# A change to a kernel

A Trainium2 kernel in Tile. Each change is traced through the code before it is run; then its result is given, and at the end why.

## The inputs

From the reference program:

~~~python
D_MODEL = 1024
BATCH = 1
SEQ = 512
DEPTH = 1
MIX_WIDTH = D_MODEL
CONV_WIDTH = MIX_WIDTH // 2
CONV_GROUPS = 8
CONV_K = 3
RET_WIDTH = MIX_WIDTH - CONV_WIDTH
RET_HEADS = 4
RET_HEAD_DIM = RET_WIDTH // RET_HEADS
RET_CHUNK = 128
ROPE_BASE = 10000.0
D_FF = 4 * D_MODEL
NORM_EPS = 1e-6
IN_COLS = 3 * CONV_WIDTH + 4 * RET_WIDTH
HEAD_DIM = 64
N_FOX_HEADS = 8
N_DSA_HEADS = 8
N_IDX_HEADS = 4
IDX_DIM = 64
TOPK_MAX = 256
Q_BLOCK = 128
N_BUCKETS = 32
MAX_DISTANCE = 128
D_FF_2 = 4 * D_MODEL
EPS = 1e-6
FOX_W = N_FOX_HEADS * HEAD_DIM
DSA_W = N_DSA_HEADS * HEAD_DIM
SPLIT_SIZES = [
    FOX_W, FOX_W, FOX_W,
    N_FOX_HEADS,
    DSA_W, DSA_W, DSA_W,
    N_IDX_HEADS * IDX_DIM,
    IDX_DIM,
    N_IDX_HEADS,
    D_MODEL, D_MODEL,
]
D_IN = int(sum(SPLIT_SIZES))
SPLIT_POINTS = [int(v) for v in np.cumsum(SPLIT_SIZES)[:-1]]
_drawn_inputs = setup_inputs
def setup_inputs(seed=0):
    out = dict(first_inputs(seed))
    for name, value in second_inputs(seed + 1).items():
        if name != "x":
            out[name + "_2"] = value
    return out
def setup_inputs(seed=0):
    import zlib
    import numpy as np
    out = dict(_drawn_inputs(seed))
    spreads = {}
    factors = {'ret_norm_g': 2.887,
     'g_norm1_2': 5.156,
     'b_forget_2': 7.234,
     'g_norm2_2': 3.928,
     'g_final_2': 2.906}
    for name, (base, spread) in spreads.items():
        noise = np.random.default_rng([zlib.crc32(name.encode()), seed]).standard_normal(out[name].shape)
        drawn = base * np.exp(spread * noise) if base else spread * noise
        out[name] = __import__('jax').numpy.asarray(drawn.astype(out[name].dtype))
    for name, factor in factors.items():
        out[name] = (out[name] * factor).astype(out[name].dtype)
    return out
~~~

## The kernel

This version passes the check below. Parts that the changes do not touch are left out, as marked.

~~~python
import numpy as np
import concourse.bass as bass
from concourse import mybir
F32 = mybir.dt.float32
F32R = mybir.dt.float32r
AF = mybir.ActivationFunctionType
OP = mybir.AluOpType
AX = mybir.AxisListType
S = 512
D = 1024
NT = S // 128
KT = D // 128
EPS = 1e-6
NEG = -1.0e30
LOWEST = -3.0e38
N_OUT = (1, S, D)
VECS = [("norm1_g", 8), ("conv_w", 12), ("conv_norm_g", 4), ("norm2_g", 8), ("final_norm_g", 8),
        ("g_norm1_2", 8), ("g_norm2_2", 8), ("b_ada_2", 48)]
VOFF, _o = {}, 0
for _n, _c in VECS:
    VOFF[_n] = _o
    _o += _c
NV = _o
def weight_groups():
    g = []
    def full(key, w, c0, n, r0=0):
        for j in range(n):
            g.append(((key, j), w, r0, 8, c0 + 256 * j, 256))
    full("rq", "w_in", 1536, 2)
# ... lines 30 to 36 left out
    for up, down in (((0, 1), 0), ((2,), 1), ((3,), 2), ((), 3)):
        for c in up:
            full("up%d" % c, "w_up", 1024 * c, 4)
        full("dn%d" % down, "w_down", 0, 4, 1024 * down)
    full("qi", "w_in_2", 3080, 1)
    for j in range(2):
# ... lines 43 to 55 left out
    for up, down in (((0, 1), 0), ((2,), 1), ((3,), 2), ((), 3)):
        for c in up:
            full("m%d" % c, "w_mlp1_2", 1024 * c, 4)
        for hf in range(2):
            for kk in range(2):
                g.append((("o%d" % down, 2 * hf + kk), "w_mlp2_2", 1024 * down + 512 * kk, 4, 512 * hf, 512))
    return g
GROUPS = weight_groups()
GIDX = {k[0]: j for j, k in enumerate(GROUPS)}
# ... lines 65 to 111 left out
def dap(ap, off, dims):
    return bass.AP(tensor=ap.tensor, offset=ap.offset + off, ap=dims)
class Kern:
    def __init__(self, nc, tc, I, out, dbg=None):
        self.nc, self.tc, self.I, self.out, self.dbg = nc, tc, I, out, dbg
        self.gdma, self.gsplit = {}, {}
        self.y, self.qkv, self.gates = {}, {}, {}
        self.pend = self.wait = None
    def S8(self, shape, dt=F32, name="s8t"):
        return self.s8.tile(shape, dt, tag="s8", name=name)
    def act(self, nk, dt, name):
        aps = []
        for t0 in range(0, nk, 4):
            t = self.S8([128, min(4, nk - t0), S], dt, name)
            aps += [t[:, j, :] for j in range(min(4, nk - t0))]
        return aps
    def W5(self, name, dt=F32, n=S):
        return self.wk.tile([128, n], dt, tag="w5", name=name)
    def X4(self, name, n=D):
        return self.wk.tile([128, n], F32, tag="x4", bufs=3, name=name)
    def P(self, tag, name):
        return self.ps.tile([128, S], F32, tag=tag, bufs={"M": 3, "A": 2, "B": 2, "C": 1}[tag], name=name)
    def small(self, n, name):
        return self.sm.tile([128, n], F32, tag="sm", name=name)
    def dump(self, name, aps):
        if self.dbg is None or name not in self.dbg:
            return
        for j, ap in enumerate(aps):
            self.nc.gpsimd.dma_start(self.dbg[name][j], ap if ap.dtype == F32 else ap.bitcast(F32))
    def col(self, name, j=0, n=1):
        o = VOFF[name] + j
        return self.V[:, o:o + n]
    def wdma(self, j):
        if j >= len(GROUPS) or j in self.gdma:
            return
        nk, ncol = GROUPS[j][3], GROUPS[j][5]
        if GROUPS[j][0] == ("qi", 0):
            raw = self.S8([128, nk, ncol], F32, "raw")
        else:
            raw = self.wp.tile([128, nk, ncol], F32, tag="raw", bufs=2, name="raw")
        self.nc.sync.dma_start(raw, self.I["wts"][j].rearrange("p (k c) -> p k c", k=nk))
        self.gdma[j] = raw
    def wsplit(self, j, part, parts=2, by_k=False):
        if j >= len(GROUPS):
            return
        nc = self.nc
        self.wdma(j)
        raw = self.gdma[j]
        nk, ncol = GROUPS[j][3], GROUPS[j][5]
        if j not in self.gsplit:
            if GROUPS[j][0] in (("qi", 0), ("m0", 0)):
                hi, lo = (self.S8([128, nk, ncol], F32R, "wqi") for _ in range(2))
            else:
                hi = self.wp.tile([128, nk, ncol], F32R, tag="whi", bufs=2, name="whi")
                lo = self.wp.tile([128, nk, ncol], F32R, tag="wlo", bufs=2, name="wlo")
            self.gsplit[j] = (hi, lo, set())
        hi, lo, done = self.gsplit[j]
        if part in done:
            return
        done.add(part)
        if by_k:
            ks = slice(part * nk // parts, (part + 1) * nk // parts)
            a, b, c = raw[:, ks, :], hi[:, ks, :], lo[:, ks, :]
        else:
            cs = slice(part * ncol // parts, (part + 1) * ncol // parts)
            a, b, c = raw[:, :, cs], hi[:, :, cs], lo[:, :, cs]
        nc.scalar.activation(b, a, AF.Copy)
        nc.vector.tensor_tensor(c, a, b.bitcast(F32), op=OP.subtract)
    def group(self, key):
        j = GIDX[key]
        for p in range(2):
            if j not in self.gsplit or len(self.gsplit[j][2]) < 2:
                self.wsplit(j, p)
        self.wdma(j + 1)
        return self.gsplit[j][0], self.gsplit[j][1]
    def mm3(self, ps, lh, ll, rh, rl, start, stop):
        mm = self.nc.tensor.matmul
        mm(ps, lh, rh, start=start, stop=False)
        mm(ps, lh, rl, start=False, stop=False)
        mm(ps, ll, rh, start=False, stop=stop)
    def tiles_T(self, cols, xh, xl, ts=slice(0, S), ks=None, part=(True, True), pss=None):
        nk = cols[0][0].shape[1]
        ks = list(range(nk)) if ks is None else ks
        n = ts.stop - ts.start
        if pss is None:
            pss = [self.P("M" if j < 3 else "C", "mmps")[:, :n] for j in range(len(cols))]
        for k in ks:
            for ps, (hi, lo, m) in zip(pss, cols):
                cs = slice(m * 128, (m + 1) * 128)
                self.mm3(ps, hi[:, k, cs], lo[:, k, cs], xh[k][:, ts], xl[k][:, ts],
                         part[0] and k == ks[0], part[1] and k == ks[-1])
        return pss
    def tile_N(self, ps, hi, lo, i, xh, xl, k0=0, nk=8, start=True, stop=True):
        mm = self.nc.tensor.matmul
        ts = slice(i * 128, (i + 1) * 128)
        for k in range(nk):
            mm(ps, xh[k0 + k][:, ts], hi[:, k, :], start=start and k == 0, stop=False)
            mm(ps, xl[k0 + k][:, ts], hi[:, k, :], start=False, stop=False)
            mm(ps, xh[k0 + k][:, ts], lo[:, k, :], start=False, stop=stop and k == nk - 1)
    def units_T(self, key, xh, xl, evac, m0=0):
        j = GIDX[key]
        nm = GROUPS[j][5] // 128
        def make(m):
            def mm():
                hi, lo = self.group(key)
                ps, = self.tiles_T([(hi, lo, m)], xh, xl)
                return lambda: evac(m0 + m, ps)
            return mm, [(j + 1, p) for p in range(2) if m == p * (nm // 2)], nm == 4
        return [make(m) for m in range(nm)]
    def units_N(self, key, xh, xl, evac):
        j = GIDX[key]
        def make(b):
            def mm():
                hi, lo = self.group(key)
                ps = self.P("M", "mmps")
                for t in range(2):
                    self.tile_N(ps[:, 256 * t:256 * t + 256], hi, lo, 2 * b + t, xh, xl)
                return lambda: evac(b, ps)
            return mm, [(j + 1, b)], False
        return [make(b) for b in range(2)]
    def later(self, f=None):
        if self.wait:
            self.wait()
        self.wait = f
    def flush(self):
        if self.pend:
            self.pend()
            self.pend = None
    def unit(self, u, front=None, fill=None, chain=None):
        if front:
            front()
        ev = u[0]()
# ... lines 244 to 255 left out
        self.pend = ev
    def rstd(self, dst, ss, n, width, bias=EPS):
        ms = self.small(width, "ms")
        if isinstance(bias, float):
            self.nc.vector.tensor_scalar(ms, ss, 1.0 / n, bias, op0=OP.mult, op1=OP.add)
        else:
            self.nc.vector.scalar_tensor_tensor(ms, ss, 1.0 / n, bias, op0=OP.mult, op1=OP.add)
        self.nc.gpsimd.tensor_tensor(dst, ms, self.mhalf[:, :width], op=OP.pow)
    def colsum(self, ps1, sq, i):
        self.nc.tensor.matmul(ps1, sq[:, i * 128:(i + 1) * 128], self.ones[:, 0:1], start=True, stop=True)
    def hilo(self, hi, lo, src, scale=None):
        nc = self.nc
        if scale is None:
            nc.scalar.activation(hi, src, AF.Copy)
            nc.vector.tensor_tensor(lo, src, hi.bitcast(F32), op=OP.subtract)
        else:
            nc.scalar.mul(hi, src, scale)
            nc.vector.scalar_tensor_tensor(lo, src, scale, hi.bitcast(F32), op0=OP.mult, op1=OP.subtract)
    def bcast_cols(self, cols, tag, name):
        ps = self.P(tag, name)
        for i in range(cols.shape[1]):
            self.nc.tensor.transpose(ps[:, i * 128:(i + 1) * 128], cols[:, i:i + 1].to_broadcast([128, 128]),
                                     self.ident)
        return ps[:, :128 * cols.shape[1]]
    def norm_apply(self, items):
        nc = self.nc
        last = None
        for hi, lo, src, g, rB, shift in items:
            t = self.W5("na")[:, :src.shape[1]]
            nc.vector.scalar_tensor_tensor(t, src, g, rB, op0=OP.mult, op1=OP.mult)
            nc.scalar.activation(hi, t, AF.Identity, bias=shift)
            if last:
                last()
            last = lambda t=t, hi=hi, lo=lo, shift=shift: nc.vector.scalar_tensor_tensor(
                lo, t, shift, hi.bitcast(F32), op0=OP.add, op1=OP.subtract)
        last()
    def start(self):
        nc, I, cp = self.nc, self.I, self.cp
        self.ones = cp.tile([128, 128], F32, name="ones")
        nc.vector.memset(self.ones, 1.0)
        self.mhalf = cp.tile([128, 16], F32, name="mhalf")
        nc.vector.memset(self.mhalf, -0.5)
        warm = self.small(1, "warm")
        nc.scalar.activation(warm, self.ones[:, 0:1], AF.Tanh)
        C = cp.tile([128, NV + 258], F32, name="C")
        nc.gpsimd.dma_start(C, I["consts"])
        self.V, self.ident = C[:, :NV], C[:, NV:NV + 128]
        self.mask, self.ind = C[:, NV + 128:NV + 256], C[:, NV + 256:NV + 258]
        self.ht = [self.S8([128, 4, S], F32, "hT") for _ in range(2)]
        self.h = [self.ht[k // 4][:, k % 4, :] for k in range(KT)]
        raw = self.wp.tile([128, 8, 256], F32, tag="raw", bufs=2, name="raw")
        w0 = I["wts"][0].rearrange("p (k c) -> p k c", k=8)
        for q in range(4):
            ks = slice(2 * q, 2 * q + 2)
            nc.sync.dma_start(self.ht[q // 2][:, 2 * (q % 2):2 * (q % 2) + 2, :], I["x_t"][:, ks, :])
            nc.sync.dma_start(raw[:, ks, :], w0[:, ks, :])
        self.gdma[0] = raw
        self.wdma(1)
        self.rope = self.S8([128, 2, S], F32, "rope")
        nc.gpsimd.dma_start(self.rope, I["k_rope"].rearrange("p (a s) -> p a s", a=2))
        ssq = self.W5("ssq1")
        uh, ul = self.act(KT, F32R, "uh"), self.act(KT, F32R, "ul")
        self.uh, self.ul = uh, ul
        pss = [self.P("M", "mmps") for _ in range(2)]
        for k in range(KT):
            if k % 2 == 0:
                self.wsplit(0, k // 2, 4, by_k=True)
                hi, lo = self.gsplit[0][:2]
            self.hilo(uh[k], ul[k], self.h[k], self.col("norm1_g", k))
            self.tiles_T([(hi, lo, 0), (hi, lo, 1)], uh, ul, ks=[k], part=(k == 0, k == 7), pss=pss)
            if k == 0:
                nc.scalar.activation(ssq, self.h[k], AF.Square)
            else:
                sq = self.W5("sq1")
                nc.scalar.activation(sq, self.h[k], AF.Square)
                nc.vector.tensor_tensor(ssq, sq, ssq, op=OP.add)
        for p in range(2):
            self.wsplit(1, p)
        self.wdma(2)
        self.ssq1 = ssq
        self.rs = cp.tile([128, 4], F32, name="rs1")
        self.rsh = cp.tile([128, 4], F32, name="rsh1")
        return pss
    def stats1(self):
        nc = self.nc
        ps = self.P("B", "st1")
        for i in range(NT):
            self.colsum(ps[:, i:i + 1], self.ssq1, i)
        self.rstd(self.rs, ps[:, 0:4], D, 4)
        nc.vector.tensor_scalar(self.rsh, self.rs, 0.5, None, op0=OP.mult)
    def spread_rstd1(self):
        nc = self.nc
        pb = self.bcast_cols(self.rs, "A", "rB")
        self.rB, self.rBB = self.W5("rB"), self.W5("rBB")
        for a in range(2):
            nc.vector.tensor_tensor(self.rope[:, a, :], pb, self.rope[:, a, :], op=OP.mult)
        nc.scalar.copy(self.rB, pb)
        nc.vector.tensor_tensor(self.rBB, self.rB, self.rB, op=OP.mult)
    def l1_inproj(self, pss0):
        nc = self.nc
        cosT, sinT = self.rope[:, 0, :], self.rope[:, 1, :]
        self.rq, self.rk = self.act(4, F32, "rq"), self.act(4, F32, "rk")
        self.rv = self.S8([128, NT, S], F32, "rv")
        self.G = self.S8([128, NT, S], F32, "G")
        self.yh, self.yl = self.act(8, F32R, "yh"), self.act(8, F32R, "yl")
        self.dec = self.S8([128, 4, S], F32, "dec")
        prod, cv = {}, {}
        rg = {}
        def late_loads():
            nc.gpsimd.dma_start(self.dec, self.I["k_dec"].rearrange("p (h s) -> p h s", h=4))
            rg["b"] = self.W5("rgb")
            nc.gpsimd.dma_start(rg["b"], dap(self.I["ret_norm_g"], 0, [[0, 128], [1, S]]))
        def ev_rope(dst):
            def ev(m, ps):
                t1, t2 = self.W5("rp1"), self.W5("rp2")
                nc.vector.tensor_tensor(t1, ps, cosT, op=OP.mult)
                nc.vector.tensor_tensor(t2[0:64], ps[64:128], sinT[0:64], op=OP.mult)
                nc.vector.tensor_tensor(t2[64:128], ps[0:64], sinT[64:128], op=OP.mult)
                nc.vector.tensor_tensor(dst[m], t1, t2, op=OP.add)
            return ev
        def ev_v(g):
            def ev(b, ps):
                for t in range(2):
                    i = 2 * b + t
                    nc.scalar.mul(self.rv[:, i, g * 256:(g + 1) * 256], ps[:, 256 * t:256 * t + 256],
                                  self.rs[:, i:i + 1])
            return ev
        def ev_g(g):
            def ev(b, ps):
                cs = slice(g * 256, (g + 1) * 256)
                for t in range(2):
                    i = 2 * b + t
                    p = ps[:, 256 * t:256 * t + 256]
                    w = self.W5("th", n=256)
                    nc.scalar.activation(w, p, AF.Tanh, scale=self.rsh[:, i:i + 1])
                    nc.vector.scalar_tensor_tensor(w, w, 1.0, p, op0=OP.add, op1=OP.mult)
                    nc.vector.scalar_tensor_tensor(self.G[:, i, cs], w, self.rsh[:, i:i + 1], rg["b"][:, cs],
                                                   op0=OP.mult, op1=OP.mult)
            return ev
        def ev_cc(j, ps):
            t = self.W5("cp", n=S + 2)
            nc.vector.memset(t[:, 0:2], 0.0)
            nc.vector.tensor_tensor(t[:, 2:], ps, self.rBB, op=OP.mult)
            prod[j] = t
        def ev_ch(j, ps):
            t = prod.pop(j)
            nc.vector.tensor_tensor(t[:, 2:], ps, t[:, 2:], op=OP.mult)
            c = self.W5("cv")
            nc.vector.tensor_scalar(c, t[:, 0:S], self.col("conv_w", j), None, op0=OP.mult)
            nc.vector.scalar_tensor_tensor(c, t[:, 1:S + 1], self.col("conv_w", 4 + j), c, op0=OP.mult, op1=OP.add)
            nc.vector.scalar_tensor_tensor(c, t[:, 2:S + 2], self.col("conv_w", 8 + j), c, op0=OP.mult, op1=OP.add)
            nc.vector.tensor_tensor(c, c, self.rB, op=OP.mult)
            cv[j] = c
        csq = {}
        def ev_cb(j, ps):
            y = cv[j]
            nc.vector.tensor_tensor(y, ps, y, op=OP.mult)
            csq[j] = self.W5("csq")
            nc.scalar.activation(csq[j], y, AF.Square)
# ... lines 415 to 475 left out
        for key, ev in (("rv", ev_v), ("rg", ev_g)):
# ... lines 477 to 482 left out
        def plan(g, *slots):
            for n in slots:
                side.setdefault(n, []).append(lambda: next(g))
# ... lines 486 to 490 left out
        hi, lo = self.group(("rq", 1))
# ... lines 492 to 495 left out
        self.tiles_T([(hi, lo, 0)], self.uh, self.ul, ks=[4, 5, 6, 7], part=(False, True), pss=q2)
# ... lines 497 to 508 left out
    def ada_start(self):
        self.cB = self.X4("cB")
        self.nc.gpsimd.dma_start(self.cB, dap(self.I["c_2"], 0, [[0, 128], [1, D]]))
        self.adac = self.cp.tile([128, 48], F32, name="adacc")
        self.adaj = 0
        self.adaw = {}
    def ada_load(self, j):
        if j < 48:
            self.adaw[j] = self.X4("adaw")
            self.nc.gpsimd.dma_start(self.adaw[j], self.I["w_ada_t"][j])
    def ada_step(self):
# ... lines 520 to 525 left out
        self.nc.vector.scalar_tensor_tensor(w, w, 1.0, self.cB, op0=OP.mult, op1=OP.mult,
                                            accum_out=self.adac[:, j:j + 1])
        self.ada_load(j + 1)
        self.adaj += 1
        if self.adaj == 48:
            self.ada_end()
    def ada_end(self):
        nc = self.nc
        self.ada = self.cp.tile([128, 48], F32, name="ada")
        nc.vector.tensor_tensor(self.ada, self.adac, self.col("b_ada_2", 0, 48), op=OP.add)
        self.cg1 = self.cp.tile([128, 8], F32, name="cg1")
        nc.vector.scalar_tensor_tensor(self.cg1, self.ada[:, 8:16], 1.0, self.col("g_norm1_2", 0, 8),
                                       op0=OP.add, op1=OP.mult)
        nc.vector.tensor_tensor(self.cg1, self.cg1, self.col("final_norm_g", 0, 8), op=OP.mult)
        self.cg2 = self.cp.tile([128, 8], F32, name="cg2")
        nc.vector.scalar_tensor_tensor(self.cg2, self.ada[:, 32:40], 1.0, self.col("g_norm2_2", 0, 8),
                                       op0=OP.add, op1=OP.mult)
        self.gh = self.cp.tile([128, 8], F32, name="gh")
        nc.vector.tensor_scalar(self.gh, self.ada[:, 16:24], 0.5, None, op0=OP.mult)
        self.dump("ada", [self.ada])
    def l1_outproj(self, tails):
        nc = self.nc
        self.u2h, self.u2l = self.act(KT, F32R, "u2h"), self.act(KT, F32R, "u2l")
        self.ssq = self.W5("ssq")
        def ev(m, ps):
            h = self.h[m]
            nc.vector.tensor_tensor(h, ps, h, op=OP.add)
            self.hilo(self.u2h[m], self.u2l[m], h, self.col("norm2_g", m))
            if m == 0:
                nc.scalar.activation(self.ssq, h, AF.Square)
            else:
                sq = self.W5("sq")
                nc.scalar.activation(sq, h, AF.Square)
                nc.vector.tensor_tensor(self.ssq, sq, self.ssq, op=OP.add)
        g0, g1 = self.group(("wo", 0)), None
        j1 = GIDX["wo", 1]
        early = [0, 1, 4, 5, 6, 7]
        c0 = [(g0[0], g0[1], m) for m in range(2)]
        p0 = self.tiles_T(c0, self.yh, self.yl, ks=early[:3], part=(True, False))
        for g in tails:
            next(g)
        self.tiles_T(c0, self.yh, self.yl, ks=early[3:], part=(False, False), pss=p0)
        for p in range(2):
            self.wsplit(j1, p)
        g1 = self.group(("wo", 1))
        c1 = [(g1[0], g1[1], m) for m in range(2)]
        p1 = [self.P("M", "mmps"), self.P("C", "mmps")]
        self.tiles_T(c1, self.yh, self.yl, ks=early[:1], part=(True, False), pss=p1)
        for g in tails:
            next(g)
        self.tiles_T(c1, self.yh, self.yl, ks=early[1:], part=(False, False), pss=p1)
        self.tiles_T(c0, self.yh, self.yl, ks=[2, 3], part=(False, True), pss=p0)
        for p in range(2):
            self.wsplit(j1 + 1, p)
        for m in range(2):
            ev(m, p0[m])
        self.tiles_T(c1, self.yh, self.yl, ks=[2, 3], part=(False, True), pss=p1)
        self.pend = lambda: [ev(2 + m, p1[m]) for m in range(2)]
        for g in (2, 3):
            for u in self.units_T(("wo", g), self.yh, self.yl, ev, 2 * g):
                self.unit(u)
        self.dump("yT", self.yh)
    def l1_rstd2(self):
        nc = self.nc
        self.r2B = self.W5("r2B")
        ps = self.P("A", "r2ps")
        nc.tensor.matmul(ps, self.ones, self.ssq, start=True, stop=True)
        t = self.W5("r2t")
        nc.vector.tensor_scalar(t, ps, 1.0 / D, EPS, op0=OP.mult, op1=OP.add)
        nc.vector.reciprocal(self.r2B, t)
    def up_evac(self, hh, hl, by=None):
        nc = self.nc
        def ev(m, ps, ts=slice(0, S)):
            r = self.W5("relu")[:, :ts.stop - ts.start]
            if by is None:
                nc.scalar.activation(r, ps, AF.Relu)
                nc.vector.tensor_tensor(r, r, r, op=OP.mult)
            else:
                nc.vector.scalar_tensor_tensor(r, ps, 0.0, by, op0=OP.max, op1=OP.mult)
                nc.vector.scalar_tensor_tensor(r, ps, 0.0, r, op0=OP.max, op1=OP.mult)
            nc.scalar.activation(hh[m][:, ts], r, AF.Copy)
            nc.vector.tensor_tensor(hl[m][:, ts], r, hh[m].bitcast(F32)[:, ts], op=OP.subtract)
        return ev
    def mlp_up(self, key, c, uh, ul, store, skip=0, by=None):
        if c not in store:
            store[c] = (self.act(8, F32R, "hdh"), self.act(8, F32R, "hdl"))
        ev = self.up_evac(*store[c], by=by)
        return [u for g in range(skip, 4) for u in self.units_T((key % c, g), uh, ul, ev, 2 * g)]
    def l1_down(self, c, store, acc):
        nc = self.nc
        hh, hl = store[c]
        def ev(m, ps, ts=slice(0, S)):
            h = self.h[m]
            if c == 0:
                nc.scalar.copy(acc[m], ps)
            elif c == 1:
                nc.vector.tensor_tensor(acc[m], ps, acc[m], op=OP.add)
            elif c == 2:
                nc.vector.tensor_tensor(acc[m], ps, acc[m], op=OP.add)
                nc.vector.tensor_tensor(acc[m], acc[m], self.r2B, op=OP.mult)
                nc.vector.tensor_tensor(h, acc[m], h, op=OP.add)
            else:
                nc.vector.tensor_tensor(h, ps, h, op=OP.add)
                self.squares(m, h)
# ... lines 630 to 633 left out
    def squares(self, m, h):
        nc = self.nc
        t = self.X4("sqn").rearrange("p (w c) -> p w c", w=2) if m else None
        d = t if m else self.sqs
        nc.scalar.activation(d[:, 0], h, AF.Square)
        nc.scalar.activation(d[:, 1], h, AF.Square, scale=self.col("final_norm_g", m))
        if m:
            self.later(lambda: nc.vector.tensor_tensor(self.sqs, t, self.sqs, op=OP.add))
# ... lines 642 to 644 left out
        acc = self.act(KT, F32, "acc")
        g = self.group(("up0", 0))
        store[0] = (self.act(8, F32R, "hdh"), self.act(8, F32R, "hdl"))
        pss = self.tiles_T([(g[0], g[1], 0), (g[0], g[1], 1)], self.u2h, self.u2l, ks=[0, 1, 2, 3], part=(True, False))
# ... lines 649 to 651 left out
        self.tiles_T([(g[0], g[1], 0), (g[0], g[1], 1)], self.u2h, self.u2l, ks=[4, 5, 6, 7], part=(False, True),
                     pss=pss)
        ev = self.up_evac(*store[0])
# ... lines 655 to 657 left out
        dn = lambda c: self.l1_down(c, store, acc)
# ... lines 659 to 674 left out
    def boundary(self):
        nc = self.nc
        uh, ul = self.act(KT, F32R, "vh"), self.act(KT, F32R, "vl")
        self.uh, self.ul = uh, ul
        hh, hl = self.hd3
        TS = [slice(0, 256), slice(256, 512)]
        fg = self.col("final_norm_g", 0, 8)
        pss, r1, rf, pb = {}, {}, {}, {}
        def mm(m, th):
            hi, lo = self.gsplit[GIDX["dn3", m // 2]][:2]
            if th == 0:
                pss[m] = self.P("M" if m < 7 else "C", "mmps")
            self.tiles_T([(hi, lo, m % 2)], hh, hl, TS[th], pss=[pss[m][:, TS[th]]])
        def ev(m, th):
            ts = TS[th]
            sq = self.W5("sqh").rearrange("p (w c) -> p w c", w=2)
            h = self.h[m][:, ts]
            nc.vector.tensor_tensor(h, pss[m][:, ts], h, op=OP.add)
            nc.scalar.activation(sq[:, 0], h, AF.Square)
            nc.scalar.activation(sq[:, 1], h, AF.Square, scale=fg[:, m:m + 1])
            self.later(lambda: nc.vector.tensor_tensor(self.sqs[:, :, ts], sq, self.sqs[:, :, ts], op=OP.add))
        def stats(th):
            ps = self.P("A", "bst")
            for w in range(2):
                for i in range(2):
                    self.colsum(ps[:, 2 * w + i:2 * w + i + 1], self.sqs[:, w], 2 * th + i)
            em = self.small(2, "em")
            rf[th] = self.cp.tile([128, 2], F32, name="rf%d" % th)
            r1[th] = self.small(2, "r1")
            nc.vector.tensor_scalar(em, ps[:, 0:2], EPS / D, EPS * EPS, op0=OP.mult, op1=OP.add)
            self.rstd(r1[th], ps[:, 2:4], D, 2, bias=em)
            self.rstd(rf[th], ps[:, 0:2], D, 2)
        def spread(th):
            pb[th] = self.bcast_cols(r1[th], "B", "r1B")
        def apply(th, ks):
            ts = TS[th]
            self.norm_apply([(uh[k][:, ts], ul[k][:, ts], self.h[k][:, ts], self.cg1[:, k:k + 1], pb[th],
                              self.ada[:, k:k + 1]) for k in ks])
        def split(key):
            for p in range(2):
                self.wsplit(GIDX[key], p)
# ... lines 716 to 745 left out
        self.kk, self.sf = self.W5("kk"), self.W5("sf")
        def first_evac(th, pss):
            nc.scalar.copy(self.sf[:, TS[th]], pss[0])
            for m in range(2):
                nc.scalar.copy(self.qi[:, m, TS[th]], pss[1 + m])
        p0 = self.tiles_T(cols, uh, ul, TS[0], ks=[0, 1, 2, 3], part=(True, False))
        stats(1)
        self.tiles_T(cols, uh, ul, TS[0], ks=[4, 5, 6, 7], part=(False, True), pss=p0)
# ... lines 754 to 756 left out
        p1 = self.tiles_T(cols, uh, ul, TS[1], pss=[self.P(t, "mmps")[:, :256] for t in "CAB"])
        split(("qf", 0))
        def rest():
            first_evac(1, p1)
            nc.vector.tensor_copy(self.kk[0:64], self.sf[0:64])
            nc.vector.tensor_copy(self.kk[64:128], self.sf[0:64])
# ... lines 763 to 779 left out
    def l2_small_load(self):
        nc = self.nc
        t = self.S8([128, 2, 8, 128], F32R, "shi")
        self.shi, self.slo = t[:, 0], t[:, 1]
        r = self.X4("sraw").rearrange("p (k c) -> p k c", k=8)
        nc.gpsimd.dma_start(r, self.I["wsmall"])
        nc.scalar.activation(self.shi, r, AF.Copy)
        nc.vector.tensor_tensor(self.slo, r, self.shi.bitcast(F32), op=OP.subtract)
    def l2_forget(self):
        nc, I = self.nc, self.I
        sf = self.sf
        bf = self.bf
        R = slice(96, 104)
# ... lines 793 to 809 left out
        self.wi = self.l2.tile([128, NT, 4], F32, tag="wi", name="wi")
# ... lines 811 to 815 left out
        self.Ft = self.l2.tile([128, NT, 8], F32, tag="Ft", name="Ft")
        nc.vector.tensor_copy(self.Ft, pF.rearrange("p (i c) -> p i c", i=NT)[:, :, 96:104])
        yield
    def bias_load(self):
        nc, I = self.nc, self.I
        self.rb = self.l2.tile([32, 8], F32, tag="rb", name="rb")
        nc.gpsimd.dma_start(self.rb, I["rel_bias_2"])
        self.oh = self.X4("oh", n=640)
        nc.gpsimd.dma_start(self.oh[0:32], I["k_onehot"])
        self.bf = self.l2.tile([128, 1], F32, tag="bf", name="bf")
        nc.gpsimd.dma_start(self.bf[96:104], dap(I["b_forget_2"], 0, [[1, 8], [1, 1]]))
    def bias_table(self):
        nc = self.nc
        t = self.X4("rbt", n=640)
        for c0, n in ((0, 512), (512, 128)):
            p = self.P("A", "rbp")
            nc.tensor.matmul(p[0:8, :n], self.rb, self.oh[0:32, c0:c0 + n], start=True, stop=True)
            nc.vector.tensor_copy(t[0:8, c0:c0 + n], p[0:8, :n])
        nc.gpsimd.dma_start(self.bd, t[0:8])
    def l2_select(self):
        nc = self.nc
        self.sel = self.S8([128, 3, S], F32, "sel")
        for i in (3, 2, 1):
            W = 128 * (i + 1)
            isc = self.W5("isc")
            for hd in range(4):
                R = slice(64 * (hd % 2), 64 * (hd % 2) + 64)
# ... lines 843 to 856 left out
            for r in range(16):
                m8 = self.sm.tile([128, 8], F32, tag="m8", bufs=2, name="m8")
# ... lines 859 to 872 left out
        def evq(m, ps):
            nc.scalar.mul(q[m], ps, 0.125)
        def evk(m, ps):
            nc.scalar.copy(k[m], ps)
        def evv(g):
            return lambda b, ps: nc.scalar.copy(v[:, 2 * b:2 * b + 2, g * 256:(g + 1) * 256],
                                                ps.rearrange("p (t c) -> p t c", t=2))
# ... lines 880 to 886 left out
    def gate_units(self, kind):
        g = self.gates[kind] = self.act(KT, F32, "g" + kind)
        ev = lambda m, ps: self.nc.scalar.activation(g[m], ps, AF.Tanh, scale=0.5)
        return [u for j in range(4) for u in self.units_T(("g" + kind, j), self.uh, self.ul, ev, 2 * j)]
    def yacts(self, kind):
        self.y[kind] = (self.act(4, F32R, "y%sh" % kind), self.act(4, F32R, "y%sl" % kind))
# ... lines 893 to 898 left out
        def ev_bf(m, ps):
            g = self.gates["f"][m]
            nc.vector.scalar_tensor_tensor(g, g, 1.0, ps, op0=OP.add, op1=OP.mult)
# ... lines 902 to 916 left out
            def front(n=n, tick=tick):
                if n in (1, 4):
                    step(fg, 1)
                if tick:
                    at.front()
# ... lines 922 to 944 left out
        def ev(m, ps):
            t = self.W5("br")
            nc.vector.scalar_tensor_tensor(t, self.gates["d"][m], 1.0, ps, op0=OP.add, op1=OP.mult)
            nc.vector.tensor_tensor(t, t, self.gates["f"][m], op=OP.add)
            self.hilo(self.mh[m], self.ml[m], t)
# ... lines 950 to 955 left out
    def l2_wout(self):
        nc = self.nc
        self.sqc = self.W5("sqc")
        TS = [slice(0, 256), slice(256, 512)]
        pss, r, pb = {}, {}, {}
        def ev(m, ps):
            x = self.x2[m]
            nc.vector.scalar_tensor_tensor(x, ps, self.gh[:, m:m + 1], x, op0=OP.mult, op1=OP.add)
            if m == 0:
                nc.scalar.activation(self.sqc, x, AF.Square)
            else:
                s = self.W5("sq2")
                nc.scalar.activation(s, x, AF.Square)
                self.later(lambda: nc.vector.tensor_tensor(self.sqc, s, self.sqc, op=OP.add))
        def evh(m, th):
            ts = TS[th]
            x = self.x2[m][:, ts]
            q = self.W5("sqh")[:, :256]
            nc.vector.scalar_tensor_tensor(x, pss[m][:, ts], self.gh[:, m:m + 1], x, op0=OP.mult, op1=OP.add)
            nc.scalar.activation(q, x, AF.Square)
            self.later(lambda: nc.vector.tensor_tensor(self.sqc[:, ts], q, self.sqc[:, ts], op=OP.add))
        def mm(m, th):
            hi, lo = self.gsplit[GIDX["wo2", m // 2]][:2]
            if th == 0:
                pss[m] = self.P("M" if m < 7 else "C", "mmps")
            self.tiles_T([(hi, lo, m % 2)], self.mh, self.ml, TS[th], pss=[pss[m][:, TS[th]]])
        def stats(th):
            ps = self.P("A", "nst")
            for i in range(2):
                self.colsum(ps[:, i:i + 1], self.sqc, 2 * th + i)
            r[th] = self.small(2, "r22")
            self.rstd(r[th], ps[:, 0:2], D, 2)
        def spread(th):
            pb[th] = self.bcast_cols(r[th], "B", "r2Bp")
        def apply(th, ks):
            ts = TS[th]
            self.norm_apply([(uh[k][:, ts], ul[k][:, ts], self.x2[k][:, ts], self.cg2[:, k:k + 1], pb[th],
                              self.ada[:, 24 + k:25 + k]) for k in ks])
        def split(key):
            for p in range(2):
                self.wsplit(GIDX[key], p)
# ... lines 997 to 1001 left out
        self.tiles_T(cols, self.mh, self.ml, ks=[4, 5, 6, 7], part=(False, True), pss=p0)
# ... lines 1003 to 1005 left out
        uh, ul = self.act(KT, F32R, "wh"), self.act(KT, F32R, "wl")
        self.uh, self.ul = uh, ul
# ... lines 1008 to 1041 left out
        split(("m0", 1))
        q1 = self.gsplit[GIDX["m0", 1]]
        c1 = [(q1[0], q1[1], m) for m in range(2)]
        self.tiles_T(c0, uh, ul, TS[0], ks=[5, 6, 7], part=(False, True), pss=pa)
        spread(1)
        apply(1, range(KT))
        pc = self.tiles_T(c1, uh, ul, TS[0], pss=[self.P(t, "mmps")[:, :256] for t in "MC"])
        for m in range(2):
            upv(m, pa[m], TS[0])
        pb_ = self.tiles_T(c0, uh, ul, TS[1])
        self.wdma(GIDX["m0", 2])
        for m in range(2):
            upv(2 + m, pc[m], TS[0])
        split(("m0", 2))
        for m in range(2):
            upv(m, pb_[m], TS[1])
        pd = self.tiles_T(c1, uh, ul, TS[1], pss=[self.P(t, "mmps")[:, :256] for t in "MC"])
        self.pend = lambda: [upv(2 + m, pd[m], TS[1]) for m in range(2)]
        self.dump("x2", self.x2)
        return store
    def x2_natural(self):
        nc = self.nc
        self.x2n = [self.S8([128, 2, D], F32, "x2n") for _ in range(2)]
        for i in range(NT):
            for hf in range(2):
                ps = self.P("AB"[hf], "x2T")
                for j in range(4):
                    nc.tensor.transpose(ps[:, j * 128:(j + 1) * 128], self.x2[4 * hf + j][:, i * 128:(i + 1) * 128],
                                        self.ident)
                nc.scalar.copy(self.x2n[i // 2][:, i % 2, hf * 512:(hf + 1) * 512], ps)
            yield
        self.gB = self.S8([128, 2, D], F32, "gB")
        nc.gpsimd.dma_start(self.gB[:, 1, :], dap(self.I["g_final_2"], 0, [[0, 128], [1, D]]))
        for hf in range(2):
            nc.scalar.copy(self.gB[:, 0, hf * 512:(hf + 1) * 512],
                           self.bcast_cols(self.ada[:, 40 + 4 * hf:44 + 4 * hf], "AB"[hf], "g2p"))
        yield
    def l2_down(self, c, store):
        nc = self.nc
        hh, hl = store[c]
        last = c == 3
        if last:
            self.ssf = self.small(8, "ssf")
        units = []
        for hf in range(2):
            cs = slice(hf * 512, (hf + 1) * 512)
            pss = {}
            def make(kk, i, hf=hf, cs=cs, pss=pss):
                key = ("o%d" % c, 2 * hf + kk)
                def ev():
                    if kk == 0:
                        return
                    t = self.W5("dt")
                    x = self.x2n[i // 2][:, i % 2, cs]
                    nc.vector.tensor_tensor(t, pss[i], self.gB[:, 0, cs], op=OP.mult)
                    nc.vector.tensor_tensor(x, t, x, op=OP.add)
                    if last:
                        nc.scalar.activation(t, x, AF.Square, accum_out=self.ssf[:, 2 * i + hf:2 * i + hf + 1])
                        if hf == 0:
                            nc.vector.tensor_tensor(x, x, self.gB[:, 1, cs], op=OP.mult)
                        else:
                            self.finish(i)
                def mm():
                    hi, lo = self.group(key)
                    if kk == 0:
                        pss[i] = self.P("A" if i < 2 else "B", "dn")
                    self.tile_N(pss[i], hi, lo, i, hh, hl, 4 * kk, 4, start=(kk == 0), stop=(kk == 1))
                    return ev
                return mm, [(GIDX[key] + 1, i // 2)] if i % 2 == 0 else [], True
            units += [make(kk, i) for kk in range(2) for i in range(NT)]
        return units
    def finish(self, i):
        nc = self.nc
        r, s1 = self.small(1, "fr"), self.small(1, "fs")
        nc.vector.tensor_tensor(s1, self.ssf[:, 2 * i:2 * i + 1], self.ssf[:, 2 * i + 1:2 * i + 2], op=OP.add)
        self.rstd(r, s1, D, 1)
        of = self.out.rearrange("b s d -> (b s) d")
        x0, x1 = (self.x2n[i // 2][:, i % 2, hf * 512:(hf + 1) * 512] for hf in range(2))
        nc.vector.scalar_tensor_tensor(x1, x1, r, self.gB[:, 1, 512:], op0=OP.mult, op1=OP.mult)
        nc.sync.dma_start(of[i * 128:(i + 1) * 128, 512:], x1)
        nc.scalar.mul(x0, x0, r)
        nc.sync.dma_start(of[i * 128:(i + 1) * 128, :512], x0)
    def l2_mlp(self, store):
        up = lambda c, **k: self.mlp_up("m%d", c, self.uh, self.ul, store, **k)
        dn = lambda c: self.l2_down(c, store)
        xn = self.x2_natural()
        for n, f in enumerate((lambda: up(0, skip=2), lambda: up(1), lambda: dn(0), lambda: up(2), lambda: dn(1),
                               lambda: up(3), lambda: dn(2), lambda: dn(3))):
            for j, u in enumerate(f()):
                if n == 0 and j < 4:
                    next(xn)
                if n == 1 and j == 0:
                    next(xn)
                self.unit(u)
        self.flush()
    def build(self, upto=99):
        tc = self.tc
        from contextlib import ExitStack
        with ExitStack() as st:
            P = lambda name, bufs, **kw: st.enter_context(tc.tile_pool(name=name, bufs=bufs, **kw))
# ... lines 1142 to 1144 left out
            self.wk = P("work", 7)
            self.sm = P("small", 8)
            self.l2 = P("l2", 1)
            dr = P("dram", 1, space=bass.MemoryType.DRAM)
            self.x1d = [dr.tile([128, S], F32, name="x1d%d" % k) for k in range(KT)]
            self.fd = dr.tile([8, S], F32, name="fd")
            self.bd = dr.tile([8, 640], F32, name="bd")
# ... lines 1152 to 1168 left out
class Attention:
    def __init__(self, K):
        self.K, self.nc = K, K.nc
        self.ticks = [(kind, h, ii) for kind in "fd" for h in range(8) for ii in ((3, 0), (2, 1))]
        self.n = 0
        self.lg, self.bh, self.PT, self.qk = {}, {}, {}, {}
        self.pv_at, self.yev = {}, None
    def done(self):
        return self.n > len(self.ticks) + 1
    def bias(self, t):
        if t >= len(self.ticks) or t % 2:
            return
        kind, h, _ = self.ticks[t]
        bh = self.K.W5("bh")
        if kind == "f":
            self.nc.sync.dma_start(bh, dap(self.K.fd, h * S, [[0, 128], [1, S]]))
        else:
            self.nc.sync.dma_start(bh, dap(self.K.bd, h * 640, [[1, 128], [1, S]]))
        self.bh[t // 2] = bh
    def prep(self, t):
# ... lines 1189 to 1196 left out
        for i in ii:
            W = 128 * (i + 1)
# ... lines 1199 to 1206 left out
    def front(self):
# ... lines 1208 to 1210 left out
        if n < len(self.ticks):
            kind, h, ii = self.ticks[n]
            q, k, _ = K.qkv[kind]
            R = slice(64 * (h % 2), 64 * (h % 2) + 64)
            self.qk[n] = []
            for i in ii:
                W = 128 * (i + 1)
# ... lines 1218 to 1249 left out
    def chain_a(self):
        nc, K, n = self.nc, self.K, self.n
        self.bias(n + 2)
        parts = []
        if n < len(self.ticks):
            lg = self.lg[n]
            o = 0
            for i, ps in zip(self.ticks[n][2], self.qk.pop(n)):
                W = 128 * (i + 1)
                st = K.sm.tile([128, 4], F32, tag="st", bufs=6, name="st")
                parts.append((lg[:, o:o + W], ps[:, :W], st))
                o += W
        for d, ps, st in parts:
# ... lines 1263 to 1265 left out
        for d, ps, st in parts:
            nc.scalar.activation(d, d, AF.Exp, bias=st[:, 1:2], accum_out=st[:, 2:3])
        self.parts = parts
    def chain_b(self):
        nc, K, n, parts = self.nc, self.K, self.n, self.parts
        for j, (dst, src) in enumerate(self.tev):
            (nc.scalar.copy if j == 0 else nc.vector.tensor_copy)(dst, src)
        if self.yev:
            self.yev()
            self.yev = None
        for d, ps, st in parts:
            nc.vector.reciprocal(st[:, 3:4], st[:, 2:3])
            nc.vector.tensor_scalar(d, d, st[:, 3:4], None, op0=OP.mult)
        self.prep(n + 1)
        self.n += 1
_INS = ["x", "norm1_g", "w_in", "conv_w", "conv_norm_g", "ret_norm_g", "w_out", "norm2_g", "w_up", "w_down",
        "final_norm_g", "c_2", "w_ada_2", "b_ada_2", "g_norm1_2", "w_in_2", "b_forget_2", "rel_bias_2",
        "w_branch_fox_2", "w_branch_dsa_2", "w_out_2", "g_norm2_2", "w_mlp1_2", "w_mlp2_2", "g_final_2"]
def kernel(**inputs):
# ... lines 1285 to 1289 left out
    I = {n: nc.dram_tensor(n, a.shape, mybir.dt.from_np(a.dtype), kind="ExternalInput").ap()
         for n, a in arrays.items()}
    out = nc.dram_tensor("out_0", N_OUT, F32, kind="ExternalOutput").ap()
# ... lines 1293 to 1297 left out
~~~

## The check

Each version is built for the chip and then run in the instruction-level simulator with its race detector on. The run must end, and the outputs must be finite and agree with the reference within bounds. A version can fail by a data race, a semaphore race, a deadlock, NaN or inf, wrong values, a read of memory that it has not written, or a refusal by the build. The simulator fills memory that was never written with NaN and refuses most reads of bytes that still belong to an earlier tile. Tile gives a tile its slot at its first write; tiles of one tag take their slots in the order in which the code first writes them, while other ready work may be reordered; a deadlock over slots is found when the kernel is built.

## Change 1, to the kernel above

~~~diff
--- before.py
+++ after.py
@@ -14,6 +14,7 @@
 NEG = -1.0e30
 LOWEST = -3.0e38
 N_OUT = (1, S, D)
+LAG = 3
 VECS = [("norm1_g", 8), ("conv_w", 12), ("conv_norm_g", 4), ("norm2_g", 8), ("final_norm_g", 8),
         ("g_norm1_2", 8), ("g_norm2_2", 8), ("b_ada_2", 48)]
 VOFF, _o = {}, 0
@@ -166,9 +167,9 @@
                 lo = self.wp.tile([128, nk, ncol], F32R, tag="wlo", bufs=2, name="wlo")
             self.gsplit[j] = (hi, lo, set())
         hi, lo, done = self.gsplit[j]
-        if part in done:
+        if (part, parts) in done:
             return
-        done.add(part)
+        done.add((part, parts))
         if by_k:
             ks = slice(part * nk // parts, (part + 1) * nk // parts)
             a, b, c = raw[:, ks, :], hi[:, ks, :], lo[:, ks, :]
@@ -305,10 +306,9 @@
         self.h = [self.ht[k // 4][:, k % 4, :] for k in range(KT)]
         raw = self.wp.tile([128, 8, 256], F32, tag="raw", bufs=2, name="raw")
         w0 = I["wts"][0].rearrange("p (k c) -> p k c", k=8)
-        for q in range(4):
-            ks = slice(2 * q, 2 * q + 2)
-            nc.sync.dma_start(self.ht[q // 2][:, 2 * (q % 2):2 * (q % 2) + 2, :], I["x_t"][:, ks, :])
-            nc.sync.dma_start(raw[:, ks, :], w0[:, ks, :])
+        for a, b in ((0, 1), (1, 2), (2, 4), (4, 6), (6, 8)):
+            nc.sync.dma_start(raw[:, a:b, :], w0[:, a:b, :])
+            nc.sync.dma_start(self.ht[a // 4][:, a % 4:a % 4 + b - a, :], I["x_t"][:, a:b, :])
         self.gdma[0] = raw
         self.wdma(1)
         self.rope = self.S8([128, 2, S], F32, "rope")
@@ -317,18 +317,26 @@
         uh, ul = self.act(KT, F32R, "uh"), self.act(KT, F32R, "ul")
         self.uh, self.ul = uh, ul
         pss = [self.P("M", "mmps") for _ in range(2)]
-        for k in range(KT):
-            if k % 2 == 0:
-                self.wsplit(0, k // 2, 4, by_k=True)
-                hi, lo = self.gsplit[0][:2]
-            self.hilo(uh[k], ul[k], self.h[k], self.col("norm1_g", k))
-            self.tiles_T([(hi, lo, 0), (hi, lo, 1)], uh, ul, ks=[k], part=(k == 0, k == 7), pss=pss)
+        def square(k):
             if k == 0:
                 nc.scalar.activation(ssq, self.h[k], AF.Square)
             else:
                 sq = self.W5("sq1")
                 nc.scalar.activation(sq, self.h[k], AF.Square)
-                nc.vector.tensor_tensor(ssq, sq, ssq, op=OP.add)
+                self.later(lambda: nc.vector.tensor_tensor(ssq, sq, ssq, op=OP.add))
+        for k in range(KT):
+            if k < 2:
+                self.wsplit(0, k, 8, by_k=True)
+            elif k % 2 == 0:
+                self.wsplit(0, k // 2, 4, by_k=True)
+            hi, lo = self.gsplit[0][:2]
+            self.hilo(uh[k], ul[k], self.h[k], self.col("norm1_g", k))
+            self.tiles_T([(hi, lo, 0), (hi, lo, 1)], uh, ul, ks=[k], part=(k == 0, k == 7), pss=pss)
+            if k >= LAG:
+                square(k - LAG)
+        for k in range(KT - LAG, KT):
+            square(k)
+        self.later()
         for p in range(2):
             self.wsplit(1, p)
         self.wdma(2)
@@ -562,24 +570,24 @@
         early = [0, 1, 4, 5, 6, 7]
         c0 = [(g0[0], g0[1], m) for m in range(2)]
         p0 = self.tiles_T(c0, self.yh, self.yl, ks=early[:3], part=(True, False))
+        for p in range(2):
+            self.wsplit(j1, p)
         for g in tails:
             next(g)
         self.tiles_T(c0, self.yh, self.yl, ks=early[3:], part=(False, False), pss=p0)
-        for p in range(2):
-            self.wsplit(j1, p)
         g1 = self.group(("wo", 1))
         c1 = [(g1[0], g1[1], m) for m in range(2)]
         p1 = [self.P("M", "mmps"), self.P("C", "mmps")]
-        self.tiles_T(c1, self.yh, self.yl, ks=early[:1], part=(True, False), pss=p1)
+        self.tiles_T(c1, self.yh, self.yl, ks=early[:2], part=(True, False), pss=p1)
         for g in tails:
             next(g)
-        self.tiles_T(c1, self.yh, self.yl, ks=early[1:], part=(False, False), pss=p1)
+        self.tiles_T(c1, self.yh, self.yl, ks=early[2:4], part=(False, False), pss=p1)
         self.tiles_T(c0, self.yh, self.yl, ks=[2, 3], part=(False, True), pss=p0)
         for p in range(2):
             self.wsplit(j1 + 1, p)
         for m in range(2):
             ev(m, p0[m])
-        self.tiles_T(c1, self.yh, self.yl, ks=[2, 3], part=(False, True), pss=p1)
+        self.tiles_T(c1, self.yh, self.yl, ks=early[4:] + [2, 3], part=(False, True), pss=p1)
         self.pend = lambda: [ev(2 + m, p1[m]) for m in range(2)]
         for g in (2, 3):
             for u in self.units_T(("wo", g), self.yh, self.yl, ev, 2 * g):
@@ -1081,46 +1089,80 @@
         hh, hl = store[c]
         last = c == 3
         if last:
-            self.ssf = self.small(8, "ssf")
+            self.ssf, self.base = self.l2.tile([128, 12], F32, name="ssf"), self.l2.tile([128, 4], F32, name="base")
         units = []
         for hf in range(2):
             cs = slice(hf * 512, (hf + 1) * 512)
             pss = {}
             def make(kk, i, hf=hf, cs=cs, pss=pss):
                 key = ("o%d" % c, 2 * hf + kk)
-                def ev():
-                    if kk == 0:
-                        return
-                    t = self.W5("dt")
+                halves = last and hf == 1 and i == NT - 1
+                def residual(ps, cs, acc):
+                    n = cs.stop - cs.start
+                    t = self.W5("dt")[:, :n]
                     x = self.x2n[i // 2][:, i % 2, cs]
-                    nc.vector.tensor_tensor(t, pss[i], self.gB[:, 0, cs], op=OP.mult)
+                    nc.vector.tensor_tensor(t, ps, self.gB[:, 0, cs], op=OP.mult)
                     nc.vector.tensor_tensor(x, t, x, op=OP.add)
                     if last:
-                        nc.scalar.activation(t, x, AF.Square, accum_out=self.ssf[:, 2 * i + hf:2 * i + hf + 1])
-                        if hf == 0:
-                            nc.vector.tensor_tensor(x, x, self.gB[:, 1, cs], op=OP.mult)
-                        else:
-                            self.finish(i)
+                        nc.scalar.activation(t, x, AF.Square, accum_out=self.ssf[:, acc:acc + 1])
+                def ev():
+                    if kk == 0 or halves:
+                        return
+                    residual(pss[i], cs, 3 * i + hf)
+                    if last:
+                        self.scaled(i, hf)
                 def mm():
                     hi, lo = self.group(key)
                     if kk == 0:
-                        pss[i] = self.P("A" if i < 2 else "B", "dn")
-                    self.tile_N(pss[i], hi, lo, i, hh, hl, 4 * kk, 4, start=(kk == 0), stop=(kk == 1))
+                        pss[i] = [self.P(t, "dn")[:, :256] for t in "MC"] if halves else self.P("AB"[i // 2], "dn")
+                    if not halves:
+                        self.tile_N(pss[i], hi, lo, i, hh, hl, 4 * kk, 4, start=(kk == 0), stop=(kk == 1))
+                        return ev
+                    for b in range(2):
+                        bs = slice(256 * b, 256 * b + 256)
+                        self.tile_N(pss[i][b], hi[:, :, bs], lo[:, :, bs], i, hh, hl, 4 * kk, 4, start=(kk == 0),
+                                    stop=(kk == 1))
+                        if kk == 1:
+                            if b == 0:
+                                self.flush()
+                            residual(pss[i][b], slice(cs.start + 256 * b, cs.start + 256 * b + 256), 3 * i + 1 + b)
+                            self.scaled(i, 1 + b)
                     return ev
                 return mm, [(GIDX[key] + 1, i // 2)] if i % 2 == 0 else [], True
             units += [make(kk, i) for kk in range(2) for i in range(NT)]
         return units
-    def finish(self, i):
-        nc = self.nc
-        r, s1 = self.small(1, "fr"), self.small(1, "fs")
-        nc.vector.tensor_tensor(s1, self.ssf[:, 2 * i:2 * i + 1], self.ssf[:, 2 * i + 1:2 * i + 2], op=OP.add)
-        self.rstd(r, s1, D, 1)
+    def scaled(self, i, part):
+        nc = self.nc
+        x = self.x2n[i // 2][:, i % 2, :]
+        g = self.gB[:, 1, :]
+        ss = self.ssf[:, 3 * i:3 * i + 3]
+        base = self.base[:, i:i + 1]
+        final = i == NT - 1
+        if part == 0:
+            nc.vector.tensor_scalar(base, ss[:, 0:1], 1.0 / D, EPS, op0=OP.mult, op1=OP.add)
+            nc.vector.tensor_tensor(x[:, :512], x[:, :512], g[:, :512], op=OP.mult)
+            return
+        if final and part == 1:
+            nc.vector.scalar_tensor_tensor(base, ss[:, 1:2], 1.0 / D, base, op0=OP.mult, op1=OP.add)
+            nc.vector.tensor_tensor(x[:, 512:768], x[:, 512:768], g[:, 512:768], op=OP.mult)
+            return
+        ms, r = self.small(1, "ms"), self.small(1, "fr")
+        nc.vector.scalar_tensor_tensor(ms, ss[:, part:part + 1], 1.0 / D, base, op0=OP.mult, op1=OP.add)
+        nc.gpsimd.tensor_tensor(r, ms, self.mhalf[:, 0:1], op=OP.pow)
         of = self.out.rearrange("b s d -> (b s) d")
-        x0, x1 = (self.x2n[i // 2][:, i % 2, hf * 512:(hf + 1) * 512] for hf in range(2))
-        nc.vector.scalar_tensor_tensor(x1, x1, r, self.gB[:, 1, 512:], op0=OP.mult, op1=OP.mult)
-        nc.sync.dma_start(of[i * 128:(i + 1) * 128, 512:], x1)
-        nc.scalar.mul(x0, x0, r)
-        nc.sync.dma_start(of[i * 128:(i + 1) * 128, :512], x0)
+        if final:
+            nc.vector.tensor_tensor(x[:, 768:], x[:, 768:], g[:, 768:], op=OP.mult)
+            self.later()
+            nc.vector.tensor_scalar(x[:, 512:], x[:, 512:], r, None, op0=OP.mult)
+            nc.sync.dma_start(of[i * 128:(i + 1) * 128, 512:], x[:, 512:])
+            nc.scalar.mul(x[:, :512], x[:, :512], r)
+            nc.scalar.dma_start(of[i * 128:(i + 1) * 128, :512], x[:, :512])
+            return
+        def end():
+            nc.scalar.mul(x[:, :512], x[:, :512], r)
+            nc.vector.scalar_tensor_tensor(x[:, 512:], x[:, 512:], r, g[:, 512:], op0=OP.mult, op1=OP.mult)
+            nc.sync.dma_start(of[i * 128:(i + 1) * 128, :], x)
+        self.later(end)
     def l2_mlp(self, store):
         up = lambda c, **k: self.mlp_up("m%d", c, self.uh, self.ul, store, **k)
         dn = lambda c: self.l2_down(c, store)
~~~

### Trace

1. Hunks in order.
 - `LAG = 3` is a new module constant.
 - `wsplit` stores `(part, parts)` in the set `done` instead of `part`.
 - `start` loads group 0 and `x_t` in five uneven pieces, with the weights first (tiles `raw`, `ht[0]`, `ht[1]`).
 - The k loop splits pieces 0 and 1 as eighths. Squares trail by three trips through `square`, and their adds go through `self.later` (tag `w5`).
 - `l1_outproj` moves `wsplit(j1, p)` ahead of the first tails and redistributes the k lists of `c1` (banks M and C).
 - `l2_down` puts `ssf` [128,12] and `base` [128,4] in pool `l2`. It adds `residual`, and the last token tile of the last half runs as two 256-column pieces in tags M and C.
 - `finish` becomes `scaled`, with delayed ends, one whole-row DMA for i below 3, and an ACT-queue DMA at the end.

2. Could the new keys in `done` skip or repeat a split? Group 0 receives (0,8), (1,8), (1,4), (2,4), (3,4).
 - With `nk` 8, the slices are 0:1, 1:2, 2:4, 4:6 and 6:8. Every k is covered once.
 - Bare parts would have collided on 1, and the tuple avoids that.
 - `group` tests `len(self.gsplit[j][2]) < 2`. Group 0 holds five entries and ordinary groups hold (0,2) and (1,2), so the count still means complete.

3. The loads: (0,1) goes to `ht[0][:, 0:1]`, (1,2) to 1:2, (2,4) to 2:4. Then (4,6) gives `ht[1][:, 0:2]` and (6,8) gives 2:4. The source is `x_t[:, a:b]` with matching shapes. All 8 rows of `h` and all 8 of `raw` are written before use. `raw` is first written ahead of `ht[0]`, but they sit in different pools.

4. Does any matmul read an unsplit k? At k=0, `wsplit(0,0,8)` writes k 0. At k=1, the eighth writes k 1. At k=2, part 1 of 4 writes 2:4, and k=3 needs nothing new. At k=4 and k=6, parts 2 and 3 write 4:6 and 6:8. `hi, lo = self.gsplit[0][:2]` follows the first split. Each read has its writer earlier in the code.

5. Is a square lost, or the sum started on unwritten bytes?
 - Trips k=3..7 call `square(0)`..`square(4)`, and the tail loop calls 5, 6, 7.
 - `square(0)` writes `ssq` whole. `square(1)` parks its add; `square(2)` writes its own `sq`, then `later` runs the add of 1, and so on.
 - `sq` is local to each call, so no closure picks up a later tile.
 - The closing `self.later()` runs the add of 7 before `self.ssq1 = ssq`.
 - `ssq` is first written before any `sq1`, as the tiles were asked for. About two `sq1` live beside it, against 7 buffers. `self.h` is not altered in this loop.

6. `l1_outproj`: `early` is [0,1,4,5,6,7].
 - `c0` is unchanged: 0,1,4 then 5,6,7 then 2,3.
 - `c1` now runs [0,1], then [4,5], then [6,7,2,3]. All eight k appear once; start falls on k 0 and stop on k 3 only.
 - The only new k before the second tails is 1, and `c0` has already read `yh[1]` earlier still. k 2 and 3 still come after both tails.
 - One group per bank (p0 in two M, p1 in M and C), so no `first_mm` clears another group's bits; the Trainium skill puts the clear at the whole 2 KiB bank.

7. Can the earlier `wsplit(j1)` deadlock over `whi`/`wlo`, 2 buffers each? wo0 holds one slot and wo1 takes the slot of the group before wo0. That group's matmuls all precede wo0's in the code, so the release does not depend on the tails. `raw` of j1 was requested by `self.wdma(j + 1)` inside `group(("wo", 0))`. The tails' bodies are left out. On the printed lines, nothing waits on something later.

8. New tiles: `self.l2.tile([128, 12], F32, name="ssf")` carries no tag. Would it share a slot with `base` under bufs 1? The `dr.tile(..., name="x1d%d" % k)` list in a bufs=1 pool holds eight live tiles distinguished by name only, and the `cp` tiles do likewise. Hence the two names get two slots. Growth is 64 bytes plus padding per partition, small; the total cannot be formed.

9. Column writers of `ssf`: `residual(pss[i], cs, 3 * i + hf)` for i 0..2 writes 0,1,3,4,6,7. i=3 writes 9 at hf 0, then 10 and 11 through `3 * i + 1 + b`. Readers: part 0 reads 3i; part 1 reads 3i+1; final part 2 reads 11. Columns 2, 5, 8 are neither written nor read. `base[:, i]` is written at part 0 by hf 0, before any hf 1 unit of that i.

10. The split tile: at kk=0, i=3, hf=1, `pss[i]` is an M and a C bank, each cut to 256.
 - `hi[:, :, bs]` is [128,4,256], so `hi[:, k, :]` fits.
 - start holds at kk 0, k 0 and stop at kk 1, k 3, each in its own bank. No other group opens in those banks between, since c=3 otherwise uses A and B.
 - M has 3 slots and C 1, and their earlier users lie earlier in the code.
 - DVE reads M while PE writes C: separate banks, so no collision.

11. Ordering at kk=1, i=3: tile_N b=0, then `self.flush()` runs the pending evacuation of i=2, then residual and `scaled(3, 1)`, then b=1 and `scaled(3, 2)`. `flush` clears `pend`, so i=2 cannot run twice. The returned `ev` leaves at `if kk == 0 or halves`, so i=3 is not doubled either. Part of `unit` is left out.

12. The arithmetic of `scaled`:
 - For i<3, ms = ss1/D + ss0/D + EPS, the same mean. r is its power -0.5 on GpSimd over SBUF operands, which is legal there.
 - The low half has g from part 0, and `end` multiplies by r. The high half gets r and g once.
 - For i=3, base gains column 10, then ms gains column 11. 512:768 and 768: each get g once, then r once. The low half gets g and r.
 - The Square reads x before g is applied in code order, and Tile orders the overwrite after it.

13. Does every output row leave? `end` 0 runs inside `later(end)` of i=1, `end` 1 inside that of i=2, and `end` 2 at `self.later()` in the final part. i=3 issues its own two DMAs from SP and ACT, both allowed issuers. At most about four `sm` tiles overlap (ms and r of two rows) against 8 buffers, so holding r until `end` does not leave a new tile without a slot. Could `self.wait` still hold an `l2_wout` add? The later statistics of `sqc` needed it run; otherwise the sum would lack a square. The lines are left out, but the sum's use forces it.

14. Weighing: no fault found. The riskiest new access is the late r and x in `end`, closed by `self.later()` in the final branch and by 8 `sm` slots. Next is the two-bank last tile, closed by separate M and C banks. Residual doubt rests on left-out lines and the schedule. The forecast is that it passes.

Verdict before the run: it passes the check (chance of passing: 86 in 100).

### Result

The version passed the check.

## Why change 1 passed

A near version read memory that it had not written, or went out of bounds:

~~~text
RuntimeError: Attempt to read data for sbuf tensor whi_122 (id: 20) accessed memory that's uninitialized
~~~

From that version to this one:

~~~diff
--- before.py
+++ after.py
@@ -168,7 +168,7 @@
             self.gsplit[j] = (hi, lo, set())
         hi, lo, done = self.gsplit[j]
-        if part in done:
+        if (part, parts) in done:
             return
-        done.add(part)
+        done.add((part, parts))
         if by_k:
             ks = slice(part * nk // parts, (part + 1) * nk // parts)
~~~

The easiest place to break is the bookkeeping in `wsplit`. In `start`, the loop now splits group 0 with two granularities: `self.wsplit(0, k, 8, by_k=True)` for k 0 and 1, then `self.wsplit(0, k // 2, 4, by_k=True)` for even k from 2. The calls are (0,8), (1,8), (1,4), (2,4), (3,4), so part number 1 occurs twice with different meanings: the slice 1:2 of eight k, then the slice 2:4.

`if (part, parts) in done:` keeps them apart, so all five run and cover k 0 to 7 once.

The near version differs only in using `if part in done:` and `done.add(part)`. There (1,4) finds 1 already recorded and returns, so k 2 and 3 of `hi` and `lo` are never written, while `tiles_T` with `ks=[k]` reads them from trip k=2. Its message, uninitialized data in `whi_122`, fits: `whi` is the name given to the `hi` tile. The message does not name the reader; likely it is the first k=2 matmul.

The rule comes from the code: a done-key must identify the slice, and a part number does so only for a fixed `parts`. That unwritten bytes are refused comes from the message.

The trace in hindsight. The forecast was right. Step 2 decided it: "Bare parts would have collided on 1, and the tuple avoids that." The near run confirms exactly that collision, and step 4 had named the write of k 2 and 3, by part 1 of 4 at trip k=2, that the near version skips.

Some closings rested on less than printed lines. Step 7 left the tails' bodies open, step 11 relied on the partly printed `unit`, step 13 inferred that a pending `sqc` add had run, and step 8 inferred separate slots for `ssf` and `base` from other tiles that differ by name. The pass shows that none of these failed in the checked run; it does not prove the inferences. Behaviour on a chip is not run.

To carry over. When a change starts splitting one tile at two granularities, check that the record of finished parts is keyed by the granularity as well as the part number, and list the slices to see that they cover the tile.
